# A change to a kernel

A Trainium2 kernel in raw Bass for eight cores. Each change is traced through the code before it is run; then its result is given, and at the end why.

## The inputs

From the reference program:

~~~python
D_MODEL = 2048
BATCH = 4
SEQ = 2048
DEPTH = 1
HEAD_DIM = 128
N_Q_HEADS = 8
N_KV_HEADS = 2
Q_PER_KV = N_Q_HEADS // N_KV_HEADS
ATTN_WIDTH = N_Q_HEADS * HEAD_DIM
KV_WIDTH = N_KV_HEADS * HEAD_DIM
FOURIER_GROUPS = 8
FOURIER_GROUP_DIM = 128
FOURIER_WIDTH = FOURIER_GROUPS * FOURIER_GROUP_DIM
MIX_WIDTH = ATTN_WIDTH + FOURIER_WIDTH
IN_WIDTH = ATTN_WIDTH + 2 * KV_WIDTH + FOURIER_WIDTH
Q_BLOCK = 128
GRID_W = 64
ROPE_THETA = 10000.0
ROPE_PAIRS = HEAD_DIM // 4
D_FF = 5632
CONV_WIDTH = 3
EPS = 1e-6
kernel_name = "hybrid_attn_fourier_convffn_encoder"
def setup_inputs(seed: int = 0) -> dict:
    key = jax.random.key(seed)
    ks = jax.random.split(key, 16)
    f32 = jnp.float32
    def nrm(k, shape, fan_in):
        return jax.random.normal(k, shape, f32) * (fan_in ** -0.5)
    def gain(k, shape):
        return 1.0 + 0.02 * jax.random.normal(k, shape, f32)
    return {
        "x": jax.random.normal(ks[0], (BATCH, SEQ, D_MODEL), f32),
        "norm1_g": gain(ks[1], (DEPTH, D_MODEL)),
        "w_in": nrm(ks[2], (DEPTH, D_MODEL, IN_WIDTH), D_MODEL),
        "q_norm_g": gain(ks[3], (DEPTH, HEAD_DIM)),
        "k_norm_g": gain(ks[4], (DEPTH, HEAD_DIM)),
        "w_fmix": nrm(ks[5], (DEPTH, FOURIER_GROUPS, FOURIER_GROUP_DIM, FOURIER_GROUP_DIM), FOURIER_GROUP_DIM),
        "attn_out_g": gain(ks[6], (DEPTH, ATTN_WIDTH)),
        "fourier_out_g": gain(ks[7], (DEPTH, FOURIER_WIDTH)),
        "w_out": nrm(ks[8], (DEPTH, MIX_WIDTH, D_MODEL), MIX_WIDTH),
        "norm2_g": gain(ks[9], (DEPTH, D_MODEL)),
        "w_up": nrm(ks[10], (DEPTH, D_MODEL, 2 * D_FF), D_MODEL),
        "conv_w": nrm(ks[11], (DEPTH, CONV_WIDTH, 2 * D_FF), CONV_WIDTH),
        "conv_b": 0.01 * jax.random.normal(ks[12], (DEPTH, 2 * D_FF), f32),
        "w_down": nrm(ks[13], (DEPTH, D_FF, D_MODEL), D_FF),
        "final_g": gain(ks[14], (D_MODEL,)),
    }
~~~

## The kernel

This version passes the check below. Parts that the changes do not touch are left out, as marked.

~~~python
import collections
from contextlib import ExitStack
import numpy as np
import ml_dtypes
import concourse.bass as bass
import concourse.mybir as mybir
from concourse.bass_utils import run_bass_kernel_spmd
F32 = mybir.dt.float32
BF16 = mybir.dt.bfloat16
F8 = mybir.dt.float8e4
AF = mybir.ActivationFunctionType
ALU = mybir.AluOpType
AX = mybir.AxisListType
D = 2048
S = 2048
# ... lines 16 to 18 left out
UT = T + 4
HD = 128
NH = 8
DFF = 5632
NCH = DFF // 128
# ... lines 24 to 59 left out
def _fill_plan():
# ... lines 61 to 70 left out
    for p in range(NPAIR + LAG):
        if p == 73:
            queue.extend(second)
        if p >= 75:
            sixth.add(p)
# ... lines 76 to 134 left out
W0_ADDS = {4: (1,), 5: (2,), 6: (3,), 0: (4, 5), 1: (6,), 2: (7,), 3: (8,), 7: (9, 10)}
N_W0 = 10
W_UNITS = [(dc, wi) for cbk, wi in ((1, 0), (1, 1), (1, 2), (2, 0), (3, 0), (2, 1), (3, 1), (2, 2), (3, 2))
           for dc in range(4 * cbk, 4 * cbk + 4)]
W_ADD = {unit: N_W0 + m + 1 for m, unit in enumerate(W_UNITS)}
BACKLOG = [(dc, wi) for wi in range(3) for dc in range(4)]
def _wout_plan():
    sums, squares, parts = [], [], []
    waiting, todo = [], []
    for m, (dc, wi) in enumerate(W_UNITS):
        now = []
        if len(waiting) > (1 if dc > 12 else 0):
            now.append(waiting.pop(0))
            if now[0][0] == 15:
                todo += [(now[0][1], k) for k in range(16)]
        sums.append(now)
        if dc < 12:
            squares.append(([BACKLOG[m]] if m < 12 else []) + [(dc, wi)])
        else:
            squares.append([])
            waiting.append((dc, wi))
        parts.append(todo[:3])
        del todo[:3]
    assert waiting == [(14, 2), (15, 2)] and not todo
    return sums, squares, parts
W_SUMS, W_SQUARES, W_PARTS = _wout_plan()
SQF_ORDER = [u for us in W_SQUARES for u in us]
SQF_AT = {u: i for i, u in enumerate(SQF_ORDER)}
SQF_RING = {}
for _u in SQF_ORDER:
    if _u[0]:
        SQF_RING[_u] = len(SQF_RING)
U2_VALUE = {(0, k): k + 1 for k in range(16)}
U2_VALUE.update({(1, k): 17 + k for k in range(16)})
U2_VALUE["edges"] = 34
# ... lines 170 to 184 stand in the diff
def _down_plan():
    plan = {c: [] for c in range(NCH)}
    n = 0
    for b in range(1, len(BLOCKS)):
        c0, size = BLOCKS[b]
        counts = [4] * size if b < len(BLOCKS) - 1 else [5, 5, 5, 5, 5, 5, 2, 0]
        for i, count in enumerate(counts):
            for place in sorted((DOWN_PLACES if i else FIRST_PLACES)[:count]):
                plan[c0 + i].append((place, n))
                n += 1
    assert n == N_DOWN
    return plan
DOWN_PLAN = _down_plan()
def down_at(c, place):
    return [n for p, n in DOWN_PLAN[c] if p == place]
def down_loads_at(c):
    return [n // 4 + 1 for _, n in DOWN_PLAN[c] if n % 4 == 0 and 2 <= n // 4 + 1 < N_DOWN // 4]
def down_col(load):
    c0, n = BLOCKS[load // 8]
    return c0 * 2048 + (load % 8) * n * 256
def last_col(q):
    return BLOCKS[-1][0] * 2048 + q * BLOCKS[-1][1] * 512
def act_slot(c):
    return c % 16
FIN_W = ((0, 512), (512, 320), (832, 192))
FIN_RING = (6, 7, 0, 1, 2, 3)
Y_AFTER = (2, 2, 3, 3, 3, 3, 2, 0)
def own_map(col0):
    if col0 < 512:
        return [(0, 128, 512 + col0, 1)]
    if col0 == 512:
        return [(0, 1, 0, 1), (1, 127, 511, -1)]
    return [(0, 128, 1024 - col0, -1)]
def z_first(t):
    return (128 * (t - 4), 1) if t >= 4 else (1 + 128 * (3 - t), 2)
# ... lines 220 to 226 left out
def build_program():
# ... lines 228 to 257 left out
    with es:
        arena = es.enter_context(nc.sbuf_tensor("arena", [128, ARENA_BYTES // 4], F32))
# ... lines 260 to 273 left out
        R_SLOT, R_F, R_Q, R_MIX, R_A, R_C = 0, 49152, 81920, 114944, 147840, 207744
# ... lines 275 to 320 left out
        mixT = at(R_MIX, 32832, BF16, "p (k t) -> p k t", t=1026)
        PT = [at(o + i * 2048, 2048, BF16) for i in range(4)]
        f_n = [at(R_A + 22528, 2048, BF16), at(o, 2048, BF16), at(o + 2048, 2048, BF16)]
        O_sb = at(o + 8192, 16384, F32, "p (t h c) -> p t h c", t=4, h=8)
        a_tm = [at(o + 24576 + i * 2048, 2048, BF16) for i in range(4)]
        sqa = at(o + 32768, 1024, BF16)
        ssh = at(o + 33792, 128, F32, "p (t h) -> p t h", t=4)
        PTh = at(o + 33920, 512, BF16)
        oh = at(o + 34432, 512, BF16)
        ohT = at(o + 34944, 128, F32, "p (k h t) -> p k h t", k=2, h=8)
        sqh = at(o + 35072, 64, BF16)
        wx = at(R_A, 16384, BF16)
        wx_kc = wx.rearrange("p (k c) -> p k c", c=512)
        hT = at(R_F, 16 * 4104, F32, "p (k t) -> p k t", t=1026)
        fcp = at(R_F + 6 * 4104, 4096)
        sqj = at(R_F + 6 * 4104 + 4096, 2048, BF16)
        acc = at(R_A + 44800, 4104)
        rT = at(R_A + 48904, 4104)
        sqf = [at(R_A + 53008 + i * 1376, 1376) for i in range(2)]
        sqb3 = [at(R_A + 55760 + i * 688, 688, BF16) for i in range(3)]
        accb = at(R_A + 57824, 2052, BF16)
        u2T = at(R_A, 32 * UT, BF16, "p (k t) -> p k t", t=UT)
        actT = at(R_MIX, 32768, BF16, "p (c t) -> p c t", t=1024)
        u_a = [[u2T[:, 8 * j:8 * j + 8, 514 * i:514 * i + 514] for j in range(2)] for i in range(2)]
        t_a = [at(R_A + 32896 + i * 8224, 8224, BF16, "p (k t) -> p k t", t=514) for i in range(3)]
        S1, S2, S4 = t_a
        S3 = u_a[1][0]
        up_w = [at(R_SLOT + 32768 + i * 8192, 8192, BF16, "p (q k c) -> p q k c", q=4, c=128) for i in range(2)]
        T1, T2, T4 = (at(R_SLOT + i * 2048, 2048, BF16, "p (k c) -> p k c", c=128) for i in range(3))
        down_w = [at(R_SLOT + 8192 + i * 4096, 4096, BF16, "p (j c) -> p j c", c=256) for i in range(2)]
        last_w = [at(R_SLOT + off, 8192, BF16, "p (j c) -> p j c", c=512) for off in (8192, 32768, 40960, 0)]
        gate, value = (at(R_SLOT + 16384 + i * 4096, 4096, F32, "p (h t) -> p h t", h=2) for i in range(2))
        m1s = [at(R_SLOT + 24576 + i * 2064, 2064, F32, "p (s c) -> p s c", c=258) for i in range(2)]
        u2s = at(R_SLOT + 28704, 2064, F32, "p (s c) -> p s c", c=258)
        ws = at(R_A + 57568, 2064, F32, "p (s c) -> p s c", c=258)
# ... lines 356 to 362 stand in the diff
            return (gate if quad[1] == "1" else value)[:, int(quad[0]) - 1].rearrange("p (s c) -> p s c", c=256)
        def quad_channel(c, quad):
            return c if quad[1] == "1" else NCH + c
        sqd = [at(R_A + i * 2048, 2048) for i in range(3)]
        sqb = [at(R_A + 6144 + i * 768, 768, BF16) for i in range(4)]
        hg = at(R_A + 9216, 12288, F32, "p (k t) -> p k t", t=192)
        accd = at(R_A + 21504, 2048)
        accdb = at(R_A + 23552, 1024, BF16)
        rd = [at(R_A + 24576 + i * 2048, 2048) for i in range(3)]
        def post_src(p):
            kind, t, _ = POSTS[p]
            bank = 2 + p if p < 4 else ring_bank(RING_OF[("post", p)])
            return bank, (128 if t < 8 or kind == "k" else 2), (2 if kind == "k" else 4)
        def post_ss(p):
            return stat[:, (p % 8) * 8:(p % 8) * 8 + 4], stat[:, (p % 8) * 8 + 4:(p % 8) * 8 + 8]
        def post_value(p):
            return 9 + p if p < 4 else tile_value(("post", p))
        def post_col(p):
            kind, t, _ = POSTS[p]
            return t if kind == "q" or t < 8 else 8 + t
        def fold_col(what):
            return f_hi if what else f_lo
        d_g1, d_gk, d_gq, d_id, d_small = (sem(n_) for n_ in ("d_g1", "d_gk", "d_gq", "d_id", "d_small"))
        d_stg = [sem(f"d_stg{i}") for i in range(4)]
        d_wk = [sem(f"d_wk{i}") for i in range(9)]
        d_wv = [sem(f"d_wv{i}") for i in range(5)]
        d_rope = [sem(f"d_rope{i}") for i in range(4)]
        d_win0, d_win1, d_win3, d_win4 = (sem(f"d_win{i}") for i in (0, 1, 3, 4))
        d_wf, d_dft, d_ccs, d_rk, d_gain = (sem(n_) for n_ in ("d_wf", "d_dft", "d_ccs", "d_rk", "d_gain"))
        d_wo0, d_wx, d_wo2, d_wo3 = (sem(n_) for n_ in ("d_wo0", "d_wx", "d_wo2", "d_wo3"))
        d_hx = [sem(f"d_hx{i}") for i in range(16)]
        d_up = [sem(f"d_up{i}") for i in range(2)]
        d_dn = [sem(f"d_dn{i}") for i in range(2)]
        d_last = [sem(f"d_last{i}") for i in range(4)]
# ... lines 397 to 399 left out
        s_w0, s_wu, s_smm, s_m, s_dn = (sem(n_) for n_ in ("s_w0", "s_wu", "s_smm", "s_m", "s_dn"))
# ... lines 401 to 404 left out
        s_sqf, s_sqb, s_rT, s_m1, s_ct, s_sg = (sem(n_) for n_ in ("s_sqf", "s_sqb", "s_rT", "s_m1", "s_ct", "s_sg"))
# ... lines 406 to 410 left out
        s_wh, s_acc, s_accb, s_u2 = (sem(n_) for n_ in ("s_wh", "s_acc", "s_accb", "s_u2"))
        s_cv, s_act, s_dh, s_fh, s_fa, s_y, s_vstep = (sem(n_) for n_ in ("s_cv", "s_act", "s_dh", "s_fh", "s_fa",
                                                                         "s_y", "s_vstep"))
        s_ts, s_u2s, s_ws, s_quad = (sem(n_) for n_ in ("s_ts", "s_u2s", "s_ws", "s_quad"))
        s_tv, s_tp = sem("s_tv"), sem("s_tp")
# ... lines 416 to 418 left out
        def _(e):
            w3 = slots_kc[0]
            w2 = slots_kc[1]
            for k in range(16):
                e.wait_ge(s_xcv, k + 1)
                if k in WK_AT:
                    e.wait_ge(d_wk[WK_AT.index(k)], 16)
# ... lines 426 to 430 left out
                for c in range(8):
                    e.matmul(ps(7, 1, c), xsq[k % 4][:, c * 128:(c + 1) * 128], onec, start=k == 0 and c == 0,
                             stop=k == 15, skip_group_check=True)
                e.matmul(ps(7, 1, 8)[0:66, :], xsq[k % 4][:, T:T + 66], onec, start=False, stop=k == 15,
                         skip_group_check=True).then_inc(s_xst, 1)
# ... lines 436 to 441 left out
            for k in range(16):
                if k in WV_AT:
                    e.wait_ge(d_wv[WV_AT.index(k)], 16)
# ... lines 445 to 501 left out
            def oth_sums(k):
                e.wait_ge(s_sq, 16 + k + 1)
                for t in range(8):
                    m = e.matmul(ps(7, 1, 16 + t), xsq[k % 4][:, t * 128:(t + 1) * 128], onec,
                                 start=k == 0 and t == 0, stop=k == 15, skip_group_check=True)
# ... lines 507 to 545 left out
            def values(p):
# ... lines 547 to 555 left out
                for j, tl in order:
# ... lines 557 to 561 left out
                    m = e.matmul(ps(PVB[n][u])[:, c:c + 129], PT[p % 4][:, j * 512 + tl * 128:j * 512 + (tl + 1) * 128],
                                 Vaug[:, sc, h // 4, 0:129], start=sc == 0 and tl % 2 == 0, stop=sc == 15,
                                 skip_group_check=True)
# ... lines 565 to 775 left out
                    e.wait_ge(d_wo2, 16)
                elif (dc, wi) == (12, 0):
                    e.wait_ge(d_wo3, 16)
                e.wait_ge(s_wh, (6, 7, 8, 5)[m_] if m_ < 4 else N_W0 + m_ - 3)
                w = wx_kc if dc < 8 else slots_kc[0 if dc < 12 else 1]
                for fc in range(16):
                    m = e.matmul(ps(m_ % 4, n), w[:, fc, (dc % 4) * 128:(dc % 4 + 1) * 128], mixT[:, fc, c0:c0 + n],
                                 start=fc == 0, stop=fc == 15)
                m.then_inc(s_wu, 1)
                for unit in W_SUMS[m_]:
                    norm_sum(*unit)
            def first_quad(quad, half):
                i, j = int(quad[0]) - 1, int(quad[1]) - 1
                c0 = 514 * i + 256 * half
                for k in range(16):
                    if (quad, half) == ("11", 0):
                        if k == 0:
                            e.wait_ge(s_u2, U2_VALUE[(0, 15)])
                        if k == 9:
                            norm_sum(14, 2)
                            norm_sum(15, 2)
                    elif (quad, half) == ("21", 0):
                        e.wait_ge(s_u2, U2_VALUE[(2, k)])
                    m = e.matmul(group(QUADS.index(quad))[:, half, :], up_w[0][:, 2 * (k // 8) + j, k % 8, :],
                                 u2T[:, k, c0:c0 + 258], start=k == 0, stop=k == 15)
                if half == 1:
                    m.then_inc(s_m, 1)
            e.wait_ge(d_up[0], 16)
            e.wait_ge(s_wh, N_W0 + len(W_UNITS))
            first_quad("11", 0)
            first_quad("12", 0)
            e.wait_ge(s_u2, U2_VALUE["edges"])
            first_quad("11", 1)
            first_quad("12", 1)
            first_quad("21", 0)
# ... lines 811 to 816 stand in the diff
                        m = e.matmul(group(g)[:, h, :], weights[:, k, :], tokens[:, k, 256 * h:256 * h + 258],
                                     start=first and k == 0, stop=last and k == 7, skip_group_check=True)
                m.then_inc(s_m, 1)
            def down_tile(n):
                load = n // 4
                cbase, nch = BLOCKS[n // 32]
                if n % 4 == 0:
                    e.wait_ge(d_dn[load % 2], 16 * (load // 2 + 1))
                if n % 32 == 0:
                    e.wait_ge(s_act, 2 * (cbase + nch))
                if n >= 2:
                    e.wait_ge(s_dh, n - 1)
                w = down_w[load % 2]
                c0, t0 = 128 * (n // 2 % 2), 512 * (n % 2)
                for j in range(nch):
# ... lines 832 to 876 stand in the diff
                for j in range(j0, j1):
                    m = e.matmul(out, last_w[dc // 4][:, j, (dc % 4) * 128:(dc % 4 + 1) * 128],
                                 actT[:, act_slot(cbase + j), t0:t0 + n], start=j == 0, stop=j == nch - 1)
                return m
            e.wait_ge(d_last[0], 16)
            e.wait_ge(s_dh, N_DOWN)
            e.wait_ge(s_act, 2 * (NCH - 1))
            for dc in range(4):
                if dc == 2:
                    e.wait_ge(s_cv, conv_value(NCH - 1, "11"))
                last_mms(ps(FIN_RING[dc]), dc, 0, 512, 0, nch - 1)
            e.wait_ge(s_act, 2 * NCH)
            for dc in range(4):
                last_mms(ps(FIN_RING[dc]), dc, 0, 512, nch - 1, nch).then_inc(s_fd, 1)
            for dc in range(4, 16):
                if dc % 4 == 0:
                    e.wait_ge(d_last[dc // 4], 16)
                if dc >= 6:
                    e.wait_ge(s_fh, dc - 5)
                last_mms(ps(FIN_RING[dc % 6]), dc, 0, 512, 0, nch).then_inc(s_fd, 1)
            def last_sum(wv, j):
                if wv == 1:
                    e.wait_ge(s_fb, j + 1)
                    e.matmul(ps(5, 320), ones, sqb[j % 4][:, 0:320], start=j == 0, stop=j == 15).then_inc(s_fm, 1)
                    return
                if j % 2 == 0:
                    e.wait_ge(s_fb, 16 + j // 2 + 1)
                e.matmul(ps(4, 192), ones, sqb[(j // 2) % 4][:, (j % 2) * 192:(j % 2 + 1) * 192], start=j == 0,
                         stop=j == 15).then_inc(s_fm, 1)
            for dc in range(16):
                e.wait_ge(s_fh, 16 + dc - 5)
                last_mms(ps(FIN_RING[(16 + dc) % 6], 320), dc, 512, 320, 0, nch).then_inc(s_fd, 1)
                if dc == 1:
                    e.wait_ge(s_fa, 15)
# ... lines 911 to 928 left out
        def _(e):
# ... lines 930 to 945 left out
            def first_norm(c0, c1, i):
                e.wait_ge(s_v1, 2 * i + 1)
                e.activation(r1[:, c0:c1], v1e[:, c0:c1], AF.Ln).then_inc(s_astep, 1)
                e.wait_ge(s_astep, step.up())
                e.activation(r1[:, c0:c1], r1[:, c0:c1], AF.Exp, scale=-0.5).then_inc(s_r1, 1)
# ... lines 951 to 1068 left out
                e.activation(rT[:, c0:c0 + n], ps(6 + wi % 2, n), AF.Ln, bias=epsc, scale=1.0 / D).then_inc(s_astep, 1)
                e.wait_ge(s_astep, step.up())
                e.activation(rT[:, c0:c0 + n], rT[:, c0:c0 + n], AF.Exp, scale=-0.5).then_inc(s_rT, 1)
            e.wait_ge(s_wh, N_W0)
            for m_, (dc, wi) in enumerate(W_UNITS):
                for d_, w_ in W_SUMS[m_]:
                    if d_ == 15:
                        norm_root(w_)
                for d_, w_ in W_SQUARES[m_]:
                    c0, n = PW[w_]
                    hv = hT[:, d_, c0:c0 + n]
                    if d_ == 0:
                        e.activation(acc[:, c0:c0 + n], hv, AF.Square)
                        continue
                    if d_ > 3:
                        e.wait_ge(s_wh, W_ADD[(d_, w_)])
                    i = SQF_RING[(d_, w_)]
                    if i >= 2:
                        e.wait_ge(s_acc, i - 1)
                    e.activation(sqf[i % 2][:, 0:n], hv, AF.Square).then_inc(s_sqf, 1)
                if dc >= 12:
                    c0, n = PW[wi]
                    q = 4 * wi + dc - 12
                    e.wait_ge(s_wh, W_ADD[(dc, wi)])
                    if q >= 3:
                        e.wait_ge(s_smm, q - 2)
                    e.activation(sqb3[q % 3][:, 0:n], hT[:, dc, c0:c0 + n], AF.Square).then_inc(s_sqb, 1)
            norm_root(2)
            def tap(c, quad):
                ch = quad_channel(c, quad)
                if c:
                    e.wait_ge(s_act, 2 * (c - 1) + int(quad[0]))
                e.activation(quad_dst(quad), quad_src(c, quad)[:, :, 1:257], AF.Identity, bias=cb[:, ch:ch + 1],
                             scale=cw[:, 3 * ch + 1:3 * ch + 2]).then_inc(s_ct, 1)
            def silu(c, quad):
# ... lines 1104 to 1125 stand in the diff
                tap(c, "11")
                e.wait_ge(s_quad, sum_value(c, "12"))
                tap(c, "12")
            silu(NCH - 1, "11")
            e.wait_ge(s_quad, sum_value(NCH - 1, "21"))
            tap(NCH - 1, "21")
            silu(NCH - 1, "21")
            e.activation(dmy[0:1, 1:2], onec[0:1], AF.Exp)
            def final_root(wv, bank):
                n = FIN_W[wv][1]
                e.activation(rd[wv][:, 0:n], ps(bank, n), AF.Ln, bias=epsc, scale=1.0 / D).then_inc(s_astep, 1)
                e.wait_ge(s_astep, step.up())
                e.activation(rd[wv][:, 0:n], rd[wv][:, 0:n], AF.Exp, scale=-0.5).then_inc(s_rd, 1)
            for dc in range(16):
                e.wait_ge(s_fh, dc + 1)
                if dc >= 4:
                    e.wait_ge(s_fa, dc - 3)
                e.activation(accd if dc == 0 else sqd[dc % 3], hT[:, dc, 1:513], AF.Square).then_inc(s_fq, 1)
            for dc in range(16):
                if dc == 1:
                    e.wait_ge(s_fs, 1)
                    final_root(0, 4)
                e.wait_ge(s_fh, 16 + dc + 1)
                if dc >= 4:
                    e.wait_ge(s_fm, dc - 3)
                e.activation(sqb[dc % 4][:, 0:320], hT[:, dc, 513:833], AF.Square).then_inc(s_fb, 1)
            for gi in range(8):
                if gi == 0:
                    e.wait_ge(s_fm, 16)
                    final_root(1, 5)
                e.wait_ge(s_fh, 32 + gi + 1)
                if gi >= 4:
                    e.wait_ge(s_fm, 2 * gi + 10)
                e.activation(sqb[gi % 4].rearrange("p (d t) -> p d t", t=192), hT[:, 2 * gi:2 * gi + 2, 833:1025],
                             AF.Square).then_inc(s_fb, 1)
# ... lines 1161 to 1165 left out
        def _(e):
# ... lines 1167 to 1180 left out
            def first_norm(c0, c1, i):
                e.wait_ge(s_xst, 16 * (i + 1))
                e.tensor_scalar(v1e[:, c0:c1], ps(7, c1 - c0, c0), 1.0 / D, EPS, ALU.mult, ALU.add).then_inc(s_v1, 1)
                e.wait_ge(s_r1, i + 1)
                e.tensor_scalar(v1e[:, c0:c1], v1e[:, c0:c1], EPS, None, ALU.mult).then_inc(s_v1, 1)
# ... lines 1186 to 1193 left out
            def post(p):
# ... lines 1195 to 1217 left out
                e.tensor_tensor(qr[p % 4][0:rows, 0:n], t1[0:rows, 0:n], t2[0:rows, 0:n], ALU.add).then_inc(s_qr, 1)
            def fold(i):
# ... lines 1220 to 1224 left out
                for u in range(2):
# ... lines 1226 to 1231 left out
                    e.scalar_tensor_tensor(fo[2 * u], pb, r1[:, 16 + ft:17 + ft], f_lo[:, ft, c], ALU.mult,
                                           ALU.subtract)
                    e.scalar_tensor_tensor(fo[2 * u + 1], pb, r1[:, 16 + ft:17 + ft], f_lo[:, ft, c], ALU.mult,
                                           ALU.add).then_inc(s_fo, 1)
                e.wait_ge(s_fo, 2 * i + 2)
                e.tensor_tensor(f_lo[:, t, c], fo[1], fo[3], ALU.add).then_inc(s_fold, 1)
                e.tensor_tensor(f_lo[:, 4 + t, c], fo[1], fo[3], ALU.subtract).then_inc(s_fold, 1)
                e.tensor_tensor(f_hi[:, t, c], fo[0], fo[2], ALU.add).then_inc(s_fold, 1)
                e.tensor_tensor(f_hi[:, 4 + t, c], fo[0], fo[2], ALU.subtract).then_inc(s_fold, 1)
# ... lines 1241 to 1262 left out
            def fill(item):
# ... lines 1264 to 1304 left out
                elif kind == "hss":
# ... lines 1306 to 1309 left out
                    e.tensor_reduce(stat[:, 98:102].rearrange("p (k t) -> p k t", t=2),
                                    ps(b, 32).rearrange("p (k h t) -> p k t h", k=2, h=8), AX.X, ALU.add).then_inc(s_zD, 1)
# ... lines 1312 to 1323 left out
            def head_squares(n):
# ... lines 1325 to 1329 left out
                e.tensor_reduce(ssh[:, :, h], sqa.rearrange("p (t c) -> p t c", t=4), AX.X, ALU.add).then_inc(s_sqr, 1)
            def attention_norm(k):
                e.wait_ge(s_sqr, 8 * k + 8)
                e.tensor_reduce(stat[:, 72 + 8 * k:76 + 8 * k], ssh, AX.X, ALU.add).then_inc(s_ssum, 1)
# ... lines 1334 to 1352 left out
            def first_add(t):
# ... lines 1354 to 1356 left out
                for i, value in enumerate(W0_ADDS[t]):
# ... lines 1358 to 1360 left out
                    e.tensor_tensor(hv, ps(banks[i], (b - a) * n).rearrange("p (d t) -> p d t", t=n), hv,
                                    ALU.add).then_inc(s_wh, 1)
# ... lines 1363 to 1396 left out
            def norm_part(wi, k):
                c0, n = PW[wi]
                dst, src, r_ = u2T[:, k, c0:c0 + n], hT[:, k, c0:c0 + n], rT[:, c0:c0 + n]
                if wi == 1:
                    dst = u2T[:, k, c0:c0 + 346].rearrange("p (s c) -> p s c", c=173)[:, :, 0:171]
                    src, r_ = src.rearrange("p (s c) -> p s c", c=171), r_.rearrange("p (s c) -> p s c", c=171)
                elif wi == 2:
                    dst = u2T[:, k, c0 + 2:c0 + 2 + n]
                if k == 0:
                    e.wait_ge(s_rT, wi + 1)
                elif k == 15:
                    e.wait_ge(s_wh, W_ADD[(15, wi)])
                e.scalar_tensor_tensor(dst, src, g2T[:, k:k + 1], r_, ALU.mult, ALU.mult).then_inc(s_u2, 1)
                if (wi, k) == (1, 15):
                    e.wait_ge(s_u2, U2_VALUE[(1, 15)])
                    for to, at_ in ((513, 515), (514, 512)):
                        e.tensor_scalar(u2T[:, :, to:to + 1], u2T[:, :, at_:at_ + 1], hm[:, 1:2], None,
                                        ALU.mult).then_inc(s_u2, 1)
            e.wait_ge(d_small, 80)
            for m_, (dc, wi) in enumerate(W_UNITS):
                c0, n = PW[wi]
                hv = hT[:, dc, c0:c0 + n]
                if dc == 12:
                    e.wait_ge(s_acc, SQF_RING[(11, wi)] + 1)
                    e.tensor_copy(accb[:, c0:c0 + n], acc[:, c0:c0 + n]).then_inc(s_accb, 1)
                e.wait_ge(s_wu, m_ + 1)
                if wi == 0:
                    e.wait_ge(d_hx[dc], 16)
                e.tensor_tensor(hv, ps(m_ % 4, n), hv, ALU.add).then_inc(s_wh, 1)
                for d_, w_ in W_SQUARES[m_]:
                    if d_ == 0:
                        continue
                    s0, n_ = PW[w_]
                    i = SQF_RING[(d_, w_)]
                    if i:
                        e.wait_ge(s_acc, i)
                    e.wait_ge(s_sqf, i + 1)
                    e.tensor_tensor(acc[:, s0:s0 + n_], acc[:, s0:s0 + n_], sqf[i % 2][:, 0:n_],
                                    ALU.add).then_inc(s_acc, 1)
                for part in W_PARTS[m_]:
                    norm_part(*part)
# ... lines 1438 to 1455 stand in the diff
                ch = quad_channel(c, quad)
                src, dst = quad_src(c, quad), quad_dst(quad)
                e.wait_ge(s_ct, tap_value(c, quad))
                e.scalar_tensor_tensor(dst, src[:, :, 0:256], cw[:, 3 * ch:3 * ch + 1], dst, ALU.mult,
                                       ALU.add).then_inc(s_cv, 1)
                e.wait_ge(s_cv, conv_value(c, quad) - 1)
                e.scalar_tensor_tensor(dst, src[:, :, 2:258], cw[:, 3 * ch + 2:3 * ch + 3], dst, ALU.mult,
                                       ALU.add).then_inc(s_cv, 1)
            def gated(c, i):
                e.wait_ge(s_cv, conv_value(c, f"{i + 1}2"))
                e.wait_ge(s_sg, 2 * c + i + 1)
                e.tensor_tensor(actT[:, act_slot(c), 512 * i:512 * i + 512], value[:, i], gate[:, i],
                                ALU.mult).then_inc(s_act, 1)
            def down_adds(c, place):
                for n in down_at(c, place):
# ... lines 1471 to 1490 stand in the diff
                    gated(c - 1, 0)
                    down_adds(c - 1, 5)
# ... lines 1493 to 1500 stand in the diff
                e.wait_ge(s_m, product_value(c, "m7"))
                e.tensor_tensor(ws, group(2), m1s[c % 2], ALU.add).then_inc(s_ws, 1)
# ... lines 1503 to 1509 stand in the diff
                conv(c, "11")
                down_adds(c, 4)
                e.wait_ge(s_m, product_value(c, "m3"))
                e.tensor_tensor(m1s[c % 2], group(1), m1s[c % 2], ALU.add).then_inc(s_quad, 1)
                if c + 1 < NCH:
                    weight_sums(c + 1)
            c = NCH - 1
            e.wait_ge(s_m, product_value(c, "m4"))
            e.tensor_tensor(u2s, group(2), u2s, ALU.add).then_inc(s_quad, 1)
            conv(c, "12")
            gated(c, 0)
            conv(c, "21")
            gated(c, 1)
            def last_add(m_, dc0, dc1, t0, n):
                hv = hT[:, dc0:dc1, 1 + t0:1 + t0 + n]
                e.wait_ge(s_fd, m_ + 1)
                e.tensor_tensor(hv, ps(FIN_RING[m_ % 6], (dc1 - dc0) * n).rearrange("p (d t) -> p d t", t=n), hv,
                                ALU.add).then_inc(s_fh, 1)
            def square_sum(j):
                if j >= 2:
                    e.wait_ge(s_fa, j - 1)
                e.wait_ge(s_fq, j + 1)
                e.tensor_tensor(accd if j < 15 else accdb, accd, sqd[j % 3], ALU.add).then_inc(s_fa, 1)
            def scale_out(dc, wv):
                t0, n = FIN_W[wv]
                hv = hT[:, dc, 1 + t0:1 + t0 + n]
                if dc == 0:
                    e.wait_ge(s_rd, wv + 1)
                if wv == 1:
                    e.wait_ge(s_fh, 16 + dc + 1)
                e.scalar_tensor_tensor(hv, hv, gFT[:, dc:dc + 1], rd[wv][:, 0:n], ALU.mult, ALU.mult).then_inc(s_y, 1)
            for dc in range(16):
                last_add(dc, dc, dc + 1, 0, 512)
                if dc >= 2:
# ... lines 1544 to 1562 left out
        def _(e):
# ... lines 1564 to 1579 left out
                e.wait_ge(d_rope[r % 4], 16 * (r // 4 + 1))
                e.tensor_tensor(ropet[r % 4], ropet[r % 4], gq_bc if POSTS[r][0] == "q" else gk_bc,
                                ALU.mult).then_inc(s_rpm, 1)
            for r in range(4):
                table(r)
            weights(slots[2], win_d[:, 0:8192], d_win0)
            e.wait_ge(s_tile, 8)
            weights(slots[0], win_d[:, 4 * 8192:5 * 8192], d_win4)
            for r in range(4, 20):
                table(r)
            e.wait_ge(s_tile, tile_value(("post", 16)))
            weights(slots[2], win_d[:, 8192:2 * 8192], d_win1)
            for r in range(20, 34):
                table(r)
            e.wait_ge(s_tile, tile_value(("post", 33)))
            weights(slots[2], win_d[:, 3 * 8192:4 * 8192], d_win3)
            e.dma_start(out=wfb, in_=wf_d).then_inc(d_wf, 16)
            e.wait_ge(s_tile, tile_value(("fold", 15)))
            weights(slots[2], wout_d[:, 0:8192], d_wo0)
            e.wait_ge(s_z, 32)
            weights(wx, wout_d[:, 8192:2 * 8192], d_wx)
            e.wait_ge(s_om, 4)
            weights(slots[0], wout_d[:, 2 * 8192:3 * 8192], d_wo2)
            weights(slots[1], wout_d[:, 3 * 8192:4 * 8192], d_wo3)
            def up_load(c):
                weights(up_w[c % 2].rearrange("p q k c -> p (q k c)"), wup_d[:, c * 4096:(c + 1) * 4096], d_up[c % 2])
            def down_load(load):
                n = BLOCKS[load // 8][1] * 256
                weights(down_w[load % 2].rearrange("p j c -> p (j c)")[:, 0:n],
                        wdn_d[:, down_col(load):down_col(load) + n], d_dn[load % 2])
            def last_load(q):
                weights(last_w[q].rearrange("p j c -> p (j c)"), wdn_d[:, last_col(q):last_col(q) + 4096], d_last[q])
            e.wait_ge(s_w0, N_W0)
            up_load(0)
            up_load(1)
# ... lines 1615 to 1623 stand in the diff
                if c + 2 == NCH:
# ... lines 1625 to 1631 stand in the diff
                    last_load(c + 3 - NCH)
            e.wait_ge(s_m, product_value(NCH - 1, "m4"))
            last_load(3)
        @block.sync
        def _(e):
            e.dma_start(out=g1T, in_=g1_d).then_inc(d_g1, 16)
            for k in (0, 2):
                e.dma_start(out=stg[k], in_=xo_d[:, k * NOWN:(k + 1) * NOWN]).then_inc(d_stg[k], 16)
            for k in range(4, 16):
                e.wait_ge(s_sq, k - 3)
                e.wait_ge(s_xcv, k - 3)
                e.dma_start(out=stg[k % 4], in_=xo_d[:, k * NOWN:(k + 1) * NOWN]).then_inc(d_stg[k % 4], 16)
            e.dma_start(out=gk_bc, in_=gk_d.partition_broadcast(128)).then_inc(d_gk, 16)
            def rope(r):
                if r >= 4:
                    e.wait_ge(s_rot, r - 3)
                row = ROPE_ROWS[r] * 128
                e.dma_start(out=ropet[r % 4], in_=rope_d[row:row + 128, :]).then_inc(d_rope[r % 4], 16)
            def other(k):
                e.wait_ge(s_sq, 13 + k)
                e.wait_ge(s_xcv, 13 + k)
                e.dma_start(out=stg[k % 4][:, 0:1024], in_=xr_d[:, k * 1024:(k + 1) * 1024]).then_inc(d_stg[k % 4], 16)
            for r in range(4):
                rope(r)
            e.dma_start(out=ident, in_=ident_d).then_inc(d_id, 16)
            e.dma_start(out=gq_bc, in_=gq_d.partition_broadcast(128)).then_inc(d_gq, 16)
            for p in range(1, 4):
                rope(p + 3)
            for what in RING:
                kind, p = what
                if kind == "post" and p + 3 < len(POSTS):
                    rope(p + 3)
                if what == ("post", 7):
                    for k in range(4):
                        other(k)
# ... lines 1667 to 1752 left out
def prep_inputs(x, norm1_g, w_in, q_norm_g, k_norm_g, w_fmix, attn_out_g, fourier_out_g, w_out, norm2_g,
# ... lines 1754 to 1764 left out
    g = w_up0[:, :DFF].reshape(2, 8, 128, NCH, 128)
    v = w_up0[:, DFF:].reshape(2, 8, 128, NCH, 128)
    gv = np.stack([g, v], axis=1)
    wup_t = np.ascontiguousarray(gv.transpose(3, 4, 0, 1, 2, 5)).reshape(128, NCH * 4096)
# ... lines 1769 to 1819 left out
~~~

## The check

Each version is built for the chip and then run in the instruction-level simulator with its race detector on. The run must end, and the outputs must be finite and agree with the reference within bounds. A version can fail by a data race, a semaphore race, a deadlock, NaN or inf, wrong values, a read of memory that it has not written, or a refusal by the build. The simulator fills memory that was never written with NaN and refuses most reads of bytes that still belong to an earlier tile. The race detector takes semaphore waits and drains, with what follows from them, as order. Queue order serves between TensorE's matmuls and transposes, except in the row-tile case below; on another engine it does not order a compute instruction's write after an earlier compute instruction's read, whatever the distance. It also counts as data races, when nothing orders them, two engines on one PSUM bank and 32-partition quadrant, reads included; two matmuls from different row tiles of one tiling mode into one bank and quadrant; and two Pool instructions in which different Q7 cores both read or both write the same 16 partitions, the cores being counted from each operand's start partition. A wait on an engine's compute instruction covers its earlier compute instructions. Most reads of SBUF or PSUM bytes last written under another tensor's name are refused, padding included.

## Change 1, to the kernel above

~~~diff
--- before.py
+++ after.py
@@ -170,15 +170,21 @@
 U2_VALUE.update({(2, k): 35 + k for k in range(16)})
 PRODUCTS = ("m1", "m6", "m7", "m5", "m2", "m3", "m4")
 QUADS = ("11", "12", "21", "22")
-TAPS = [QUADS] + [("22", "11", "12", "21")] * (NCH - 1)
+NPLAIN = 2
+TAPS = [QUADS] * NPLAIN + [("22", "11", "12", "21")] * (NCH - NPLAIN)
 def product_value(c, name):
-    return QUADS.index(name) + 1 if c == 0 else 4 + 7 * (c - 1) + PRODUCTS.index(name) + 1
+    if c < NPLAIN:
+        return 4 * c + QUADS.index(name) + 1
+    return 4 * NPLAIN + 7 * (c - NPLAIN) + PRODUCTS.index(name) + 1
+N_SUMS = {"S2": 5, "S4": 6, "S3": 7}
+def nth(c):
+    return c - NPLAIN + 1
 def tap_value(c, quad):
     return 4 * c + TAPS[c].index(quad) + 1
 def conv_value(c, quad):
     return 8 * c + 2 * TAPS[c].index(quad) + 2
 def sum_value(c, quad):
-    return 3 * (c - 1) + ("22", "12", "21").index(quad) + 1
+    return 3 * (c - NPLAIN) + ("22", "12", "21").index(quad) + 1
 N_DOWN = 32 * (len(BLOCKS) - 1)
 DOWN_PLACES = (0, 2, 4, 5, 3)
 FIRST_PLACES = (2, 3, 4, 5, 5)
@@ -356,7 +362,7 @@
         def group(g):
             return psum[:, 1024 * g:1024 * g + 1024].rearrange("p (s c) -> p s c", c=512)[:, :, 0:258]
         def quad_src(c, quad):
-            if c == 0:
+            if c < NPLAIN:
                 return group(QUADS.index(quad))
             return {"11": group(0), "12": m1s[c % 2], "21": u2s, "22": ws}[quad]
         def quad_dst(quad):
@@ -811,6 +817,17 @@
             first_quad("22", 0)
             first_quad("21", 1)
             first_quad("22", 1)
+            for c in range(1, NPLAIN):
+                e.wait_ge(d_up[c % 2], 16 * (c // 2 + 1))
+                for quad in QUADS:
+                    i, j = int(quad[0]) - 1, int(quad[1]) - 1
+                    e.wait_ge(s_cv, conv_value(c - 1, quad))
+                    for k in range(16):
+                        for h in range(2):
+                            c0 = 514 * i + 256 * h
+                            m = e.matmul(group(QUADS.index(quad))[:, h, :], up_w[c % 2][:, 2 * (k // 8) + j, k % 8, :],
+                                         u2T[:, k, c0:c0 + 258], start=k == 0, stop=k == 15, skip_group_check=True)
+                    m.then_inc(s_m, 1)
             def product(g, tokens, weights, first, last):
                 for k in range(8):
                     for h in range(2):
@@ -832,45 +849,45 @@
                     m = e.matmul(ps(6 + n % 2), w[:, j, c0:c0 + 128], actT[:, act_slot(cbase + j), t0:t0 + 512],
                                  start=j == 0, stop=j == nch - 1)
                 m.then_inc(s_dn, 1)
-            for c in range(1, NCH):
+            for c in range(NPLAIN, NCH):
                 w = up_w[c % 2]
                 e.wait_ge(d_up[c % 2], 16 * (c // 2 + 1))
                 e.wait_ge(s_cv, conv_value(c - 1, "11"))
                 product(0, u_a[0][0], w[:, 0], True, False)
                 for n in down_at(c, 0):
                     down_tile(n)
-                if c == 1:
-                    e.wait_ge(s_ts, 2)
-                    e.wait_ge(s_cv, conv_value(0, "12"))
+                if c == NPLAIN:
+                    e.wait_ge(s_ts, N_SUMS["S2"])
+                    e.wait_ge(s_cv, conv_value(c - 1, "12"))
                 else:
                     e.wait_ge(s_quad, sum_value(c - 1, "12"))
-                e.wait_ge(s_tv, 2 * c)
+                e.wait_ge(s_tv, 2 * nth(c))
                 product(1, S2, T2, True, False)
-                if c == 1:
-                    e.wait_ge(s_ts, 3)
-                    e.wait_ge(s_cv, conv_value(0, "21"))
+                if c == NPLAIN:
+                    e.wait_ge(s_ts, N_SUMS["S3"])
+                    e.wait_ge(s_cv, conv_value(c - 1, "21"))
                 else:
                     e.wait_ge(s_quad, sum_value(c - 1, "21"))
-                e.wait_ge(s_tp, 2 * c - 1)
+                e.wait_ge(s_tp, 2 * nth(c) - 1)
                 product(2, S3, w[:, 1], True, False)
                 for n in down_at(c, 2):
                     down_tile(n)
-                e.wait_ge(s_u2s, c)
+                e.wait_ge(s_u2s, nth(c))
                 product(1, S1, T1, False, False)
                 for n in down_at(c, 3):
                     down_tile(n)
-                e.wait_ge(s_m1, c)
+                e.wait_ge(s_m1, nth(c))
                 product(0, u_a[0][1], w[:, 2], False, True)
                 for n in down_at(c, 4):
                     down_tile(n)
-                if c == 1:
-                    e.wait_ge(s_ts, 4)
+                if c == NPLAIN:
+                    e.wait_ge(s_ts, N_SUMS["S4"])
                 e.wait_ge(s_quad, sum_value(c, "22"))
                 product(1, S4, w[:, 3], False, True)
                 for n in down_at(c, 5):
                     down_tile(n)
-                e.wait_ge(s_ws, c)
-                e.wait_ge(s_tp, 2 * c)
+                e.wait_ge(s_ws, nth(c))
+                e.wait_ge(s_tp, 2 * nth(c))
                 product(2, u_a[1][1], T4, False, True)
             cbase, nch = BLOCKS[-1]
             def last_mms(out, dc, t0, n, j0, j1):
@@ -1104,22 +1121,23 @@
                 e.wait_ge(s_cv, conv_value(c, quad))
                 e.activation(quad_dst(quad), quad_dst(quad), AF.Silu).then_inc(s_sg, 1)
             e.wait_ge(d_small, 80)
-            for quad in QUADS:
-                e.wait_ge(s_m, product_value(0, quad))
-                tap(0, quad)
-            silu(0, "11")
-            silu(0, "21")
-            for c in range(1, NCH):
-                if c > 1:
+            for c in range(NPLAIN):
+                for i in "12":
+                    for quad in (i + "1", i + "2"):
+                        e.wait_ge(s_m, product_value(c, quad))
+                        tap(c, quad)
+                    if (c, i) != (NPLAIN - 1, "2"):
+                        silu(c, i + "1")
+            for c in range(NPLAIN, NCH):
+                if c > NPLAIN:
                     silu(c - 1, "11")
                     e.wait_ge(s_quad, sum_value(c - 1, "21"))
                     tap(c - 1, "21")
                 e.wait_ge(s_m, product_value(c, "m1"))
-                if c > 2:
+                if c > NPLAIN + 1:
                     e.wait_ge(s_cv, conv_value(c - 2, "12"))
                 e.activation(m1s[c % 2], group(0), AF.Copy).then_inc(s_m1, 1)
-                if c > 1:
-                    silu(c - 1, "21")
+                silu(c - 1, "21")
                 e.wait_ge(s_quad, sum_value(c, "22"))
                 tap(c, "22")
                 e.wait_ge(s_m, product_value(c, "m2"))
@@ -1438,18 +1456,29 @@
             def weight_sums(c):
                 w = up_w[c % 2]
                 e.wait_ge(d_up[c % 2], 16 * (c // 2 + 1))
-                if c > 1:
+                if c > NPLAIN:
                     e.wait_ge(s_m, product_value(c - 1, "m5"))
                 e.tensor_tensor(T1, w[:, 1], w[:, 0], ALU.subtract).then_inc(s_tv, 1)
-                e.wait_ge(s_tv, 2 * c - 1)
+                e.wait_ge(s_tv, 2 * nth(c) - 1)
                 e.tensor_tensor(T2, w[:, 3], T1, ALU.subtract).then_inc(s_tv, 1)
                 e.tensor_tensor(w[:, 1], w[:, 3], w[:, 1], ALU.subtract).then_inc(s_tp, 1)
             def fourth_sum(c):
-                if c > 1:
+                if c > NPLAIN:
                     e.wait_ge(s_m, product_value(c - 1, "m4"))
-                e.wait_ge(s_tv, 2 * c)
+                e.wait_ge(s_tv, 2 * nth(c))
                 e.tensor_tensor(T4, up_w[c % 2][:, 2], T2, ALU.subtract).then_inc(s_tp, 1)
-            weight_sums(1)
+            def token_sum(name, c0, c1):
+                a11, a12, a21, a22 = (u_a[i][j][:, :, c0:c1] for i in range(2) for j in range(2))
+                s1, s2, s4 = (t_[:, :, c0:c1] for t_ in (S1, S2, S4))
+                out, a, b, op = {"S1": (s1, a21, a22, ALU.add), "S2": (s2, s1, a11, ALU.subtract),
+                                 "S4": (s4, a12, s2, ALU.subtract), "S3": (a21, a11, a21, ALU.subtract)}[name]
+                e.tensor_tensor(out, a, b, op).then_inc(s_ts, 1)
+            e.wait_ge(s_u2, U2_VALUE["edges"])
+            token_sum("S1", 0, 172)
+            e.wait_ge(s_ts, 1)
+            token_sum("S2", 0, 172)
+            e.wait_ge(s_ts, 2)
+            token_sum("S4", 0, 172)
             for k in range(16):
                 norm_part(2, k)
             def conv(c, quad):
@@ -1471,20 +1500,28 @@
                     hv = hT[:, (n // 2) % 16, 1 + 512 * (n % 2):513 + 512 * (n % 2)]
                     e.wait_ge(s_dn, n + 1)
                     e.tensor_tensor(hv, ps(6 + n % 2), hv, ALU.add).then_inc(s_dh, 1)
-            e.wait_ge(s_u2, U2_VALUE[(2, 15)])
-            e.tensor_tensor(S1, u_a[1][0], u_a[1][1], ALU.add).then_inc(s_ts, 1)
-            e.wait_ge(s_ts, 1)
-            e.tensor_tensor(S2, S1, u_a[0][0], ALU.subtract).then_inc(s_ts, 1)
             conv(0, "11")
             conv(0, "12")
+            e.wait_ge(s_u2, U2_VALUE[(2, 15)])
+            token_sum("S1", 172, 514)
+            e.wait_ge(s_ts, 4)
+            token_sum("S2", 172, 514)
             gated(0, 0)
-            e.wait_ge(s_m, product_value(0, "21"))
-            e.tensor_tensor(S3, u_a[0][0], u_a[1][0], ALU.subtract).then_inc(s_ts, 1)
             conv(0, "21")
             conv(0, "22")
-            e.tensor_tensor(S4, u_a[0][1], S2, ALU.subtract).then_inc(s_ts, 1)
-            for c in range(1, NCH):
-                if c > 1:
+            e.wait_ge(s_ts, N_SUMS["S2"])
+            token_sum("S4", 172, 514)
+            gated(0, 1)
+            conv(1, "11")
+            conv(1, "12")
+            weight_sums(NPLAIN)
+            gated(1, 0)
+            e.wait_ge(s_m, product_value(1, "22"))
+            token_sum("S3", 0, 514)
+            conv(1, "21")
+            conv(1, "22")
+            for c in range(NPLAIN, NCH):
+                if c > NPLAIN:
                     e.wait_ge(s_m, product_value(c - 1, "m4"))
                     e.tensor_tensor(u2s, group(2), u2s, ALU.add).then_inc(s_quad, 1)
                     conv(c - 1, "12")
@@ -1493,8 +1530,8 @@
                     conv(c - 1, "21")
                 down_adds(c, 0)
                 e.wait_ge(s_m, product_value(c, "m6"))
-                e.wait_ge(s_m1, c)
-                if c > 1:
+                e.wait_ge(s_m1, nth(c))
+                if c > NPLAIN:
                     e.wait_ge(s_cv, conv_value(c - 1, "21"))
                 e.tensor_tensor(u2s, group(1), m1s[c % 2], ALU.add).then_inc(s_u2s, 1)
                 gated(c - 1, 1)
@@ -1503,7 +1540,7 @@
                 fourth_sum(c)
                 down_adds(c, 2)
                 e.wait_ge(s_m, product_value(c, "m5"))
-                e.wait_ge(s_ws, c)
+                e.wait_ge(s_ws, nth(c))
                 e.tensor_tensor(ws, group(1), ws, ALU.add).then_inc(s_quad, 1)
                 down_adds(c, 3)
                 conv(c, "22")
@@ -1615,9 +1652,10 @@
             e.wait_ge(s_wu, W_UNITS.index((11, 2)) + 1)
             down_load(0)
             down_load(1)
-            e.wait_ge(s_m, product_value(0, "22"))
-            up_load(2)
-            for c in range(1, NCH):
+            for c in range(NPLAIN):
+                e.wait_ge(s_m, product_value(c, "22"))
+                up_load(c + 2)
+            for c in range(NPLAIN, NCH):
                 for load in down_loads_at(c):
                     e.wait_ge(s_dn, 4 * (load - 1))
                     down_load(load)
@@ -1625,7 +1663,7 @@
                     e.wait_ge(s_dn, N_DOWN)
                     last_load(0)
                 e.wait_ge(s_m, product_value(c, "m3"))
-                e.wait_ge(s_tp, 2 * c)
+                e.wait_ge(s_tp, 2 * nth(c))
                 if c + 2 < NCH:
                     up_load(c + 2)
                 else:
~~~

### Trace

1. The hunks, in order.
 - Constants: `NPLAIN = 2`. `TAPS`, `product_value` and `sum_value` are rebased, and `nth` and `N_SUMS` are new. Semaphores s_m, s_ct, s_cv, s_quad, s_ts, and through `nth` s_tv, s_tp, s_u2s, s_m1, s_ws.
 - `quad_src`: chunks 0 and 1 read PSUM groups 0–3 (group g is banks 2g and 2g+1).
 - TensorE: a plain chunk 1 is added. The product loop starts at c = 2, with waits through `nth` and `N_SUMS`.
 - ScalarE: taps and silus of two plain chunks; loop conditions shifted.
 - VectorE: `weight_sums` and `fourth_sum` rebased. `token_sum` forms S1, S2 and S4 in two column pieces, 0:172 and 172:514, the first before `norm_part(2, k)`. S3 is formed in place later.
 - VectorE: order of conv and gated for chunks 0 and 1; rebased loop waits.
 - Pool: up loads 2 and 3 after the plain chunks; rebased waits.

2. s_m counts. `product_value(0,"22")` = 4, `product_value(1,"11")` = 5, `product_value(1,"22")` = 8, and `product_value(2,"m1")` = 8+0+0+1 = 9. TensorE increments four times per plain chunk and then seven per chunk, in the order m1, m6, m7, m5, m2, m3, m4. For the last chunk, c = 43, m4 is 8+287+7 = 302 = 8+42·7. The counts agree.

3. s_cv and s_ct. `TAPS[1]` is QUADS, so `conv_value(1,"11")` = 10 and `conv_value(1,"22")` = 16; chunk 2 begins with "22" at 18. VectorE issues conv(0,·) in QUADS order, then conv(1,11), (1,12), (1,21), (1,22), then "22" of chunk 2. ScalarE taps run in the same order. These counts match.

4. Can plain chunk 1 overwrite a PSUM group still being read? `e.wait_ge(s_cv, conv_value(c - 1, quad))` asks for 2, 4, 6, 8. Each is the second conv of that quad, which follows its tap through s_ct and the first conv through s_cv. Both readers of the two banks are finished.

5. Do the plain chunks deadlock? VectorE's `gated(0,0)` waits s_sg ≥ 1; `silu(0,"11")` follows tap "12" and waits s_cv 2, already issued. `tap(1,"11")` waits s_act ≥ 1, which `gated(0,0)` gives. `gated(0,1)` needs s_sg 2, from `silu(0,"21")`, after conv (0,21). `weight_sums(2)` needs d_up[0] = 32; `up_load(2)` waits only s_m 4. `gated(1,0)` needs s_sg 3, and the wait for s_m 8 needs s_cv 8, already issued. No cycle appears. `silu(1,"21")` comes in the c = 2 trip, which matches s_sg = 4.

6. S3 in place. It writes `a21` = u2T columns 514:1028 after s_m 8, so all plain matmuls have read them. VectorE's own earlier reads for S1 are covered by its waits s_ts ≥ 1, 4 and 5. The s_ts order is S1 1, S2 2, S4 3, S1 4, S2 5, S4 6, S3 7, in agreement with `N_SUMS`.

7. Are the inputs of the first pieces written? `norm_part(1,·)` writes 346 columns less the two gaps, as two runs of 171, so n = 342. The edge lines fill 513 and 514, so c0+171 = 513 and c0 = 342. The third window is then 684 to 1026, which agrees with rT's 4104 bytes = 1026 fp32. Piece 0:172 reads columns 0–171 and 514–685. With the wait `U2_VALUE["edges"]` = 34 these are all written; window 2 starts at 686. The inputs are sound.

8. What do the destinations overlie? From `t_a`: S1 is R_A+32896 to 41120, S2 is 41120 to 49344, and S4 is 49344 to 57568. Also on R_A: acc 44800–48904, rT 48904–53008, sqf 53008–55760, sqb3 55760–57824. Each sum row k is 1028 bytes, and the first piece writes 344 bytes of it.
 - S1 touches none of these.
 - S2 rows 4–7 (45232–48660) touch acc. The last acc read is `tensor_copy` to accb at unit 32, (12,2). Running `_wout_plan`, (15,1) is popped at unit 29, so parts (1,0..15) fall on units 29–34 and the edges come at unit 34. The wait s_u2 ≥ 34 covers the earlier copy. S2 closes.

9. S4, same test. Row 2 is 49344+2056 = 51400 to 51744, and row 3 is 52428 to 52772. The third window of rT starts at 48904+684·4 = 51640 and ends at 53008. Thus `token_sum("S4", 0, 172)` writes 51640–51744 and 52428–52772 inside rT's third window.

10. Is that window dead by then? The next VectorE lines are `norm_part(2, k)`, whose `r_` is `rT[:, c0:c0 + n]` with c0 = 684. It waits `s_rT` ≥ 3, produced by ScalarE's `norm_root(2)`, which writes exactly that window with Ln and then rewrites it with Exp. The window is live. The replaced code formed S4 after conv (0,22), following all window-2 norms; the move puts it ahead.

11. Does anything order VectorE's S4 write against ScalarE's rT write? VectorE's waits before it are s_u2 ≥ 34 and s_ts ≥ 1, 2, all on its own work; its latest s_rT wait is 2, for window 1. On the other side, `norm_root(2)` needs `norm_sum(15,2)`, which TensorE issues inside `first_quad("11", 0)` at k = 9. That needs s_wh and s_u2 = 16, before its own edges wait; the squares depend on s_wh additions. None asks for s_ts. The Trainium skill's architecture page says engines run in parallel and synchronize only through semaphores, so the two writes are unordered. Whichever lands last, the detector has an unordered pair.

12. A second overlap. S4 row 7 is 56540 to 56884. sqb3[1] is 56448 to 57136. Unit (14,2) has q = 4·2+2 = 10 and uses sqb3[10 % 3] = sqb3[1]. ScalarE writes it, and TensorE reads it in `norm_sum(14, 2)`. VectorE's S4 write waits on neither the read nor its s_smm count. The body of `norm_sum` is left out, but ScalarE's write of that buffer is printed.

13. Remaining places. In `weight_sums`, T1 and T2 sit at R_SLOT and are written later than before. Pool's `up_load(3)` waits s_m 8, so up_w[1] has been read by chunk 1. The down tiles on banks 6 and 7 depend on BLOCKS, which is left out. No further fault is shown.

14. Forecast. The counters and chunk 1's PSUM handoffs hold. The early S4 piece writes over rT's third window, and over sqb3[1], while ScalarE and TensorE are still using them, with no semaphore between. If S4 lands after the Exp, the norms would also be wrong in value, but the unordered access exists on every schedule and is met first. A data race is expected.

Verdict before the run: it fails with a data race (chance of passing: 3 in 100).

### Result

The version failed with a data race.

~~~text
RaceCondition: Single-core race (core 0)
WRITE(arena) without proper synchronization with prior op READ(arena) which is PE instruction #4320, but this WRITE is only synchronized with PE instructions through #4319.
Prior Instruction I-4875 :  PE Matmult out=[dt.float32@psum_set+3072:[[4096, 128], [1, 342]]] in=[dt.bfloat16@arena_set+101800:[[106240, 128], [1, 342]], dt.bfloat16@arena_set+105476:[[106240, 128], [1, 128]]] start_tensor_calc=False stop_tensor_calc=False tile_size=(128, 128) tile_position=(0, 0)  update:S[s_smm]++1
Current Instruction I-15242 : DVE TensorTensor out=[dt.bfloat16@arena_set+98592:[[106240, 128], [514, 8], [1, 172]]] in=[dt.bfloat16@arena_set+82144:[[106240, 128], [1028, 8], [1, 172]], dt.bfloat16@arena_set+94480:[[106240, 128], [514, 8], [1, 172]]] op=AluOpType.subtract  update:S[s_ts]++1
~~~

## Trying a fix

Steps 9 to 12 found it; step 12 named row 7 over sqb3[1], while the message shows row 6 (R_A+55512 to 55856) over sqb3[0] (55760). PE #4320 is `norm_sum(13, 2)`, issued after unit 35's last matmul, #4319, the end of what s_wu covers. The first S4 piece must wait for window 2's norms.

~~~diff
--- before.py
+++ after.py
@@ -1478,6 +1478,4 @@
             e.wait_ge(s_ts, 1)
             token_sum("S2", 0, 172)
-            e.wait_ge(s_ts, 2)
-            token_sum("S4", 0, 172)
             for k in range(16):
                 norm_part(2, k)
@@ -1504,4 +1502,6 @@
             conv(0, "12")
             e.wait_ge(s_u2, U2_VALUE[(2, 15)])
+            e.wait_ge(s_ts, 2)
+            token_sum("S4", 0, 172)
             token_sum("S1", 172, 514)
             e.wait_ge(s_ts, 4)
~~~

The piece now follows the wait for `U2_VALUE[(2, 15)]`, so the norms' reads of rT are over, and through s_rT 3 ScalarE's writes and likely all norm sums are too. It stays third on s_ts, so `N_SUMS` and the waits for 4 and 5 hold. The early S1 and S2 pieces touch neither rT nor sqb3. What remains is a second fault in the rebased loop or at a left-out line, such as a down tile on bank 6 or 7. Chance of passing: 85 in 100.

The patched version passed the check.

The pass bears out that the reported read is closed once the first S4 piece follows the wait for `U2_VALUE[(2, 15)]`; the patched version was not run on a chip. The patch cures the fault, and the same move clears rT's third window and `sqb3[1]`. It gives up only the early place of that S4 piece; S1 and S2 keep theirs. The moved `e.wait_ge(s_ts, 2)` adds nothing there. That s_rT 3 covers the norm sums rests on left-out lines, as "likely" admits. Printed lines cover them by another path: the patched S4 piece follows `conv(0, "11")`, whose s_ct wait is for a tap that waited s_m 1, and TensorE gives that count after all the norm sums.

## Why change 1 failed

The rule is the message's own: a wait that reaches one TensorE instruction does not cover the next. Before the change, S4 was formed after `conv(0, "22")`. By then `norm_part(2, 0)` had waited s_rT 3, and `conv` had waited for taps behind s_m increments that follow the sums on TensorE.

The architecture page calls unsynchronized access by parallel engines a real hazard. Results on a chip could therefore be wrong, most plainly where S4 crosses the live third window of `rT` (not run).

The trace in hindsight. The forecast was right. Steps 9 to 12 decided it: the early S4 piece lands on buffers of the norm stage that are still live.

Step 11 is false in "VectorE's waits before it are s_u2 ≥ 34 and s_ts ≥ 1, 2, all on its own work": the unit loop also waits s_wu up to 36, a TensorE count.

The `rT` and `sqb3[1]` overlaps recount correctly but were not reported; in the patched version S4 still lies on those bytes, but it is written only after their last uses. Step 12 rested partly on the left-out `norm_sum`, and step 13 on BLOCKS. The pass settles step 13's doubt for the simulator.

To carry over. When a write into overlaid memory is moved earlier, list by byte range, row by row, every buffer under it, and check that a semaphore wait, directly or through a chain of waits, reaches the last reader and writer of each; a wait on a matmul does not cover the next TensorE instruction.
